# Gated-delta chunk inverse: the running transpose of T taken by PE transposes and ScalarE copies instead of a second matmul update, with the semaphore counts changed to match

A Trainium2 kernel in raw Bass, reviewed for correctness before it was run.

## The reference

~~~python
import math
import jax, jax.numpy as jnp
from jax import lax
import numpy as np
D_MODEL = 1024
BATCH = 1
SEQ = 128
DEPTH = 2
DEC_BATCH = 1
DEC_SEQ = 512
PAST_LEN = 128
GRID_W = 64
HEAD_DIM = 64
MIX_WIDTH = D_MODEL
GROUP_WIDTH = MIX_WIDTH // 4
N_HEADS_A = GROUP_WIDTH // HEAD_DIM
KV_HEADS_A = 2
Q_PER_KV = N_HEADS_A // KV_HEADS_A
N_HEADS_C = GROUP_WIDTH // HEAD_DIM
N_FOURIER_GROUPS = GROUP_WIDTH // HEAD_DIM
FOURIER_GROUP_DIM = HEAD_DIM
SHORT_CONV = 3
DELTA_CHUNK = 64
Q_BLOCK = 128
ROPE_THETA = 10000.0
D_FF = 2816
N_MOD = 9
EPS = 1e-6
SPLIT_SIZES = (N_HEADS_A * HEAD_DIM, KV_HEADS_A * HEAD_DIM, KV_HEADS_A * HEAD_DIM,
               GROUP_WIDTH, GROUP_WIDTH, GROUP_WIDTH,
               GROUP_WIDTH, GROUP_WIDTH, GROUP_WIDTH, GROUP_WIDTH,
               N_HEADS_C, N_HEADS_C, N_HEADS_C, N_HEADS_C,
               GROUP_WIDTH)
PROJ_WIDTH = sum(SPLIT_SIZES)
kernel_name = 'hybrid_diffusion_parallel_groups_step'
def split_cols(t):
    offs = [int(o) for o in np.cumsum(SPLIT_SIZES)[:-1]]
    return jnp.split(t, offs, axis=-1)
def rms_norm(x, g):
    x32 = x.astype(jnp.float32)
    y = x32 * lax.rsqrt(jnp.mean(x32 * x32, axis=-1, keepdims=True) + EPS)
    return (y * g.astype(jnp.float32)).astype(x.dtype)
def l2_norm(x):
    return x * lax.rsqrt(jnp.sum(x * x, axis=-1, keepdims=True) + EPS)
def rope_2d(x):
    L = x.shape[1]
    rows = L // GRID_W
    r, cl = jnp.meshgrid(jnp.arange(rows), jnp.arange(GRID_W), indexing='ij')
    pos_r = r.reshape(-1).astype(jnp.float32)
    pos_c = cl.reshape(-1).astype(jnp.float32)
    quarter = HEAD_DIM // 4
    half = HEAD_DIM // 2
    inv_freq = ROPE_THETA ** (-jnp.arange(quarter, dtype=jnp.float32) / quarter)
    def rot(xh, pos):
        ang = pos[:, None] * inv_freq[None, :]
        cos = jnp.cos(ang)[None, :, None, :].astype(x.dtype)
        sin = jnp.sin(ang)[None, :, None, :].astype(x.dtype)
        x1, x2 = xh[..., :quarter], xh[..., quarter:]
        return jnp.concatenate([x1 * cos - x2 * sin, x2 * cos + x1 * sin], axis=-1)
    return jnp.concatenate([rot(x[..., :half], pos_r), rot(x[..., half:], pos_c)], axis=-1)
def block_attention(q, k, v):
    Bn, Lq = q.shape[0], q.shape[1]
    nb = Lq // Q_BLOCK
    qb = jnp.moveaxis(q.reshape(Bn, nb, Q_BLOCK, KV_HEADS_A, Q_PER_KV, HEAD_DIM), 1, 0)
    scale = HEAD_DIM ** -0.5
    def one_block(qi):
        s = jnp.einsum('bqhgd,bkhd->bhgqk', qi, k).astype(jnp.float32) * scale
        p = jax.nn.softmax(s, axis=-1).astype(v.dtype)
        return jnp.einsum('bhgqk,bkhd->bqhgd', p, v)
    o = lax.map(one_block, qb)
    return jnp.moveaxis(o, 0, 1).reshape(Bn, Lq, N_HEADS_A * HEAD_DIM)
def depthwise_conv(u, w):
    K = w.shape[0]
    pad = K // 2
    L = u.shape[1]
    up = jnp.pad(u, ((0, 0), (pad, pad), (0, 0)))
    y = up[:, 0:L] * w[0]
    for j in range(1, K):
        y = y + up[:, j:j + L] * w[j]
    return y
def chunk_gated_delta(q, k, v, g, beta, s0):
    Bn, H, L, dk = q.shape
    dv = v.shape[-1]
    C = DELTA_CHUNK
    n = L // C
    q = q.reshape(Bn, H, n, C, dk)
    k = k.reshape(Bn, H, n, C, dk)
    v = v.reshape(Bn, H, n, C, dv)
    g = g.reshape(Bn, H, n, C)
    beta = beta.reshape(Bn, H, n, C)
    gc = jnp.cumsum(g, axis=-1)
    idx = jnp.arange(C)
    incl = idx[:, None] >= idx[None, :]
    strict = idx[:, None] > idx[None, :]
    decay = jnp.exp(jnp.where(incl, gc[..., :, None] - gc[..., None, :], -jnp.inf))
    kb = k * beta[..., None]
    vb = v * beta[..., None]
    lmat = jnp.where(strict, jnp.einsum('bhncd,bhnjd->bhncj', kb, k) * decay, 0.0)
    eye = jnp.eye(C, dtype=jnp.float32)
    t_inv = lax.linalg.triangular_solve(eye + lmat, jnp.broadcast_to(eye, lmat.shape),
                                        left_side=True, lower=True, unit_diagonal=True)
    u = t_inv @ vb
    w = t_inv @ (kb * jnp.exp(gc)[..., None])
    aqk = jnp.einsum('bhncd,bhnjd->bhncj', q, k) * decay
    qg = q * jnp.exp(gc)[..., None]
    kdec = k * jnp.exp(gc[..., -1:] - gc)[..., None]
    glast = jnp.exp(gc[..., -1])
    def step(S, xs):
        u_c, w_c, qg_c, aqk_c, kdec_c, gl = xs
        v_new = u_c - w_c @ S
        o_c = qg_c @ S + aqk_c @ v_new
        S = S * gl[..., None, None] + jnp.swapaxes(kdec_c, -1, -2) @ v_new
        return S, o_c
    xs = tuple(jnp.moveaxis(a, 2, 0) for a in (u, w, qg, aqk, kdec, glast))
    S, o = lax.scan(step, s0, xs)
    o = jnp.moveaxis(o, 0, 2).reshape(Bn, H, L, dv)
    return o, S
def gated_deltanet(qc, kc, vc, zc, beta_f, beta_b, a_f, a_b, conv_w, a_log, dt_bias, norm_g, s0):
    f32 = jnp.float32
    Bn, L, _ = qc.shape
    qkv = jax.nn.silu(depthwise_conv(jnp.concatenate([qc, kc, vc], axis=-1), conv_w).astype(f32))
    q, k, v = jnp.split(qkv, 3, axis=-1)
    def heads(t):
        return jnp.swapaxes(t.reshape(Bn, L, N_HEADS_C, HEAD_DIM), 1, 2)
    q = l2_norm(heads(q)) * HEAD_DIM ** -0.5
    k = l2_norm(heads(k))
    v = heads(v)
    decay_rate = jnp.exp(a_log.astype(f32))
    dtb = dt_bias.astype(f32)
    def gates(b_raw, a_raw, d):
        beta = jax.nn.sigmoid(b_raw.astype(f32))
        g = -decay_rate[d] * jax.nn.softplus(a_raw.astype(f32) + dtb[d])
        return jnp.swapaxes(beta, 1, 2), jnp.swapaxes(g, 1, 2)
    bf, gf = gates(beta_f, a_f, 0)
    bb, gb = gates(beta_b, a_b, 1)
    s0 = s0.astype(f32)
    o_f, s_f = chunk_gated_delta(q, k, v, gf, bf, s0[:, 0])
    def rev(t):
        return jnp.flip(t, axis=2)
    o_b, s_b = chunk_gated_delta(rev(q), rev(k), rev(v), rev(gb), rev(bb), s0[:, 1])
    o = jnp.swapaxes(o_f + rev(o_b), 1, 2)
    z = zc.astype(f32).reshape(Bn, L, N_HEADS_C, HEAD_DIM)
    o = rms_norm(o, norm_g) * jax.nn.silu(z)
    return o.reshape(Bn, L, GROUP_WIDTH).astype(qc.dtype), jnp.stack([s_f, s_b], axis=1)
def fourier_mix(xd):
    Bn, L, _ = xd.shape
    t = xd.astype(jnp.float32).reshape(Bn, L, N_FOURIER_GROUPS, FOURIER_GROUP_DIM)
    y = jnp.fft.fft2(t, axes=(1, 3), norm='ortho').real
    return y.reshape(Bn, L, GROUP_WIDTH).astype(xd.dtype)
def swiglu(h, w1, w3, w2):
    return (jax.nn.silu(h @ w1) * (h @ w3)) @ w2
def token_mix(h, lp, ctx):
    Bn, L, _ = h.shape
    (qa, ka, va, gate_b, gate_c, xb, qc, kc, vc, zc,
     beta_f, beta_b, a_f, a_b, xd) = split_cols(h @ lp['w_in'])
    qa = rms_norm(qa.reshape(Bn, L, N_HEADS_A, HEAD_DIM), lp['q_norm'])
    ka = rms_norm(ka.reshape(Bn, L, KV_HEADS_A, HEAD_DIM), lp['k_norm'])
    va = va.reshape(Bn, L, KV_HEADS_A, HEAD_DIM)
    if ctx is None:
        k_all, v_all = ka, va
        s0 = jnp.zeros((Bn, 2, N_HEADS_C, HEAD_DIM, HEAD_DIM), jnp.float32)
    else:
        k_ctx, v_ctx, s0 = ctx
        qa = rope_2d(qa)
        k_all = jnp.concatenate([jnp.swapaxes(k_ctx, 1, 2).astype(ka.dtype), rope_2d(ka)], axis=1)
        v_all = jnp.concatenate([jnp.swapaxes(v_ctx, 1, 2).astype(va.dtype), va], axis=1)
    o_a = block_attention(qa.reshape(Bn, L, KV_HEADS_A, Q_PER_KV, HEAD_DIM), k_all, v_all)
    o_b = gate_b * depthwise_conv(gate_c * xb, lp['conv_b_w'])
    o_c, s_end = gated_deltanet(qc, kc, vc, zc, beta_f, beta_b, a_f, a_b, lp['conv_c_w'],
                                lp['delta_a_log'], lp['delta_dt_bias'], lp['delta_norm'], s0)
    o_d = fourier_mix(xd)
    out = jnp.concatenate([o_a, o_b, o_c, o_d], axis=-1) @ lp['w_out']
    return out, jnp.swapaxes(ka, 1, 2), jnp.swapaxes(va, 1, 2), s_end.astype(h.dtype)
def trunk_layer(x, cond, lp, ctx):
    mod = (jax.nn.silu(cond) @ lp['mod_w'] + lp['mod_b'])[:, None, :]
    sh1, sc1, g1, shm, scm, gm, sh2, sc2, g2 = jnp.split(mod, N_MOD, axis=-1)
    h = rms_norm(x, lp['norm_ffn1']) * (1.0 + sc1) + sh1
    x = x + 0.5 * g1 * swiglu(h, lp['ffn1_w1'], lp['ffn1_w3'], lp['ffn1_w2'])
    h = rms_norm(x, lp['norm_mix']) * (1.0 + scm) + shm
    out, k_new, v_new, s_new = token_mix(h, lp, ctx)
    x = x + gm * out
    h = rms_norm(x, lp['norm_ffn2']) * (1.0 + sc2) + sh2
    x = x + 0.5 * g2 * swiglu(h, lp['ffn2_w1'], lp['ffn2_w3'], lp['ffn2_w2'])
    return x, k_new, v_new, s_new
def setup_inputs(seed: int = 0) -> dict:
    key = jax.random.key(seed)
    ks = jax.random.split(key, 32)
    f32 = jnp.float32
    def nrm(k, shape, scale):
        return jax.random.normal(k, shape, f32) * scale
    def gain(k, shape):
        return 1.0 + 0.02 * jax.random.normal(k, shape, f32)
    dt = jnp.exp(jax.random.uniform(ks[25], (DEPTH, 2, N_HEADS_C), f32,
                                    math.log(1e-3), math.log(0.1)))
    return {
        'x_prompt': nrm(ks[0], (BATCH, SEQ, D_MODEL), 1.0),
        'x_sample': nrm(ks[1], (DEC_BATCH, DEC_SEQ, D_MODEL), 1.0),
        'c': nrm(ks[2], (DEC_BATCH, D_MODEL), 1.0),
        'cache_k': nrm(ks[3], (DEC_BATCH, DEPTH, KV_HEADS_A, PAST_LEN, HEAD_DIM), 1.0),
        'cache_v': nrm(ks[4], (DEC_BATCH, DEPTH, KV_HEADS_A, PAST_LEN, HEAD_DIM), 1.0),
        'state_delta': nrm(ks[5], (DEC_BATCH, DEPTH, 2, N_HEADS_C, HEAD_DIM, HEAD_DIM), 0.1),
        'c_ctx': nrm(ks[6], (D_MODEL,), 1.0),
        'mod_w': nrm(ks[7], (DEPTH, D_MODEL, N_MOD * D_MODEL), D_MODEL ** -0.5),
        'mod_b': nrm(ks[8], (DEPTH, N_MOD * D_MODEL), 0.02),
        'norm_ffn1': gain(ks[9], (DEPTH, D_MODEL)),
        'norm_mix': gain(ks[10], (DEPTH, D_MODEL)),
        'norm_ffn2': gain(ks[11], (DEPTH, D_MODEL)),
        'ffn1_w1': nrm(ks[12], (DEPTH, D_MODEL, D_FF), D_MODEL ** -0.5),
        'ffn1_w3': nrm(ks[13], (DEPTH, D_MODEL, D_FF), D_MODEL ** -0.5),
        'ffn1_w2': nrm(ks[14], (DEPTH, D_FF, D_MODEL), D_FF ** -0.5),
        'ffn2_w1': nrm(ks[15], (DEPTH, D_MODEL, D_FF), D_MODEL ** -0.5),
        'ffn2_w3': nrm(ks[16], (DEPTH, D_MODEL, D_FF), D_MODEL ** -0.5),
        'ffn2_w2': nrm(ks[17], (DEPTH, D_FF, D_MODEL), D_FF ** -0.5),
        'w_in': nrm(ks[18], (DEPTH, D_MODEL, PROJ_WIDTH), D_MODEL ** -0.5),
        'w_out': nrm(ks[19], (DEPTH, MIX_WIDTH, D_MODEL), MIX_WIDTH ** -0.5),
        'q_norm': gain(ks[20], (DEPTH, HEAD_DIM)),
        'k_norm': gain(ks[21], (DEPTH, HEAD_DIM)),
        'conv_b_w': nrm(ks[22], (DEPTH, SHORT_CONV, GROUP_WIDTH), SHORT_CONV ** -0.5),
        'conv_c_w': nrm(ks[23], (DEPTH, SHORT_CONV, 3 * GROUP_WIDTH), SHORT_CONV ** -0.5),
        'delta_a_log': jnp.log(jax.random.uniform(ks[24], (DEPTH, 2, N_HEADS_C), f32, 1.0, 16.0)),
        'delta_dt_bias': dt + jnp.log(-jnp.expm1(-dt)),
        'delta_norm': gain(ks[26], (DEPTH, HEAD_DIM)),
        'final_norm': gain(ks[27], (D_MODEL,)),
    }
def reference(x_prompt, x_sample, c, cache_k, cache_v, state_delta, c_ctx,
              mod_w, mod_b, norm_ffn1, norm_mix, norm_ffn2,
              ffn1_w1, ffn1_w3, ffn1_w2, ffn2_w1, ffn2_w3, ffn2_w2,
              w_in, w_out, q_norm, k_norm, conv_b_w, conv_c_w,
              delta_a_log, delta_dt_bias, delta_norm, final_norm):
    yp = x_prompt
    ys = x_sample
    cond_ctx = c_ctx[None, :]
    k_list, v_list, s_list = [], [], []
    for l in range(DEPTH):
        lp = {
            'mod_w': mod_w[l], 'mod_b': mod_b[l],
            'norm_ffn1': norm_ffn1[l], 'norm_mix': norm_mix[l], 'norm_ffn2': norm_ffn2[l],
            'ffn1_w1': ffn1_w1[l], 'ffn1_w3': ffn1_w3[l], 'ffn1_w2': ffn1_w2[l],
            'ffn2_w1': ffn2_w1[l], 'ffn2_w3': ffn2_w3[l], 'ffn2_w2': ffn2_w2[l],
            'w_in': w_in[l], 'w_out': w_out[l], 'q_norm': q_norm[l], 'k_norm': k_norm[l],
            'conv_b_w': conv_b_w[l], 'conv_c_w': conv_c_w[l],
            'delta_a_log': delta_a_log[l], 'delta_dt_bias': delta_dt_bias[l],
            'delta_norm': delta_norm[l],
        }
        yp, k_l, v_l, s_l = trunk_layer(yp, cond_ctx, lp, None)
        k_list.append(k_l)
        v_list.append(v_l)
        s_list.append(s_l)
        ys, _, _, _ = trunk_layer(ys, c, lp, (cache_k[:, l], cache_v[:, l], state_delta[:, l]))
    y_prompt = rms_norm(yp, final_norm)
    y_sample = rms_norm(ys, final_norm)
    new_cache_k = jnp.stack(k_list, axis=1)
    new_cache_v = jnp.stack(v_list, axis=1)
    new_state_delta = jnp.stack(s_list, axis=1)
    return (y_prompt, y_sample, new_cache_k, new_cache_v, new_state_delta)
_drawn_inputs = setup_inputs
def setup_inputs(seed=0):
    import zlib
    import numpy as np
    out = dict(_drawn_inputs(seed))
    spreads = {}
    factors = {'cache_k': 4.942,
     'cache_v': 4.276,
     'norm_ffn1': 3.94,
     'norm_ffn2': 5.953,
     'q_norm': 33.438,
     'k_norm': 20.625,
     'delta_norm': 28.822,
     'final_norm': 29.081}
    for name, (base, spread) in spreads.items():
        noise = np.random.default_rng([zlib.crc32(name.encode()), seed]).standard_normal(out[name].shape)
        drawn = base * np.exp(spread * noise) if base else spread * noise
        out[name] = __import__('jax').numpy.asarray(drawn.astype(out[name].dtype))
    for name, factor in factors.items():
        out[name] = (out[name] * factor).astype(out[name].dtype)
    return out
~~~

## The kernel before

This version passed the check below.

Parts that the change does not touch are left out, as marked.

~~~python
from contextlib import ExitStack
import concourse.bass as bass
from concourse import mybir
F32 = mybir.dt.float32
F32R = mybir.dt.float32r
ALU = mybir.AluOpType
ACT = mybir.ActivationFunctionType
AX = mybir.AxisListType
P = 128
D = 1024
KC = D // P
DEPTH = 2
CTX, LAT = 128, 512
T = CTX + LAT
NT = T // P
FF = 2816
HEAD = 64
PROJ = 2576
NMOD = 9
MODC = NMOD * KC
EPS = 1e-6
BLK = 256
NB_FF = FF // BLK
NB_MOD = NMOD * D // BLK
MOD_STEPS = NB_MOD // 2
MOD_AHEAD = MOD_STEPS - (NB_FF - 1)
STREAMS = ((0, 0, CTX), (1, CTX, T))
HALVES = ((0, 320), (320, 640))
V_MODB, V_NORM, V_CONVB, V_CONVC, V_QN, V_KN, V_DN = 0, MODC, MODC + 24, MODC + 30, MODC + 48, MODC + 49, MODC + 50
V_ROWS = MODC + 51
C_QA, C_KA, C_VA, C_GB, C_GC, C_XB, C_QC, C_KC, C_VC, C_ZC, C_XD = 0, 2, 3, 4, 6, 8, 10, 12, 14, 16, 18
COL_ROWS = 2304
COL_XD = 2320
LEVELS = 7
TT_TILE = 2 * LEVELS - 1
NORMS = (C_QA, C_QA + 1, C_KA, C_KC, C_KC + 1, C_QC, C_QC + 1)
T_ID, T_ONE, T_MASK, T_NEG, T_TRI, T_SUM, T_BC, T_ROT = 0, 128, 256, 256 + 2 * LEVELS * 128, 0, 0, 0, 0
T_TRI = T_NEG + 256
T_SUM = T_TRI + 256
T_BC = T_SUM + 98
T_ROT = T_BC + 7 * 128
T_SC = T_ROT + 128
T_SEL = T_SC + 2
T_ALL = T_SEL + 2
U_COS, U_SIN, U_DFT, U_CL, U_SL, U_CC, U_SCX = 0, 512, 1024, 1280, 1280 + 2048, 1280 + 4096, 1280 + 4096 + 128
U_ALL = U_SCX + 128
RAW_FF1, RAW_MIX, RAW_FF2, RAW_LAYER = 0, 11, 16, 27
UN_FF1, UN_MIX = 0, 11
def un_ff2(u):
    return 15 if u == 3 else 16
def un_layer(u):
    return un_ff2(u) + NB_FF
OUT_BLOCKS = (1, 1, 2)
ACC_FF1, ACC_PROJ, ACC_OUT, ACC_FF2, ACC_LAYER = 0, 88, 110, 118, 206
class Event:
    def __init__(self, sem, per_layer, credit=0):
# ... lines 57 to 59 left out
def build(nc, a, tables, mixer_tables, outs):
    with ExitStack() as ctx:
        ps_all = ctx.enter_context(nc.psum_tensor("ps", [P, 4096], F32))
# ... lines 63 to 78 left out
        PT = PTt[:].rearrange("p (c t) -> p c t", c=21)
# ... lines 80 to 82 left out
        PS = PT[:, 20, :]
# ... lines 84 to 112 left out
        def dn(name, off, d, cols):
            return ar(f"{name}{d}", d * 6144 + off, cols)
        dd = []
        for d in range(2):
            f4 = lambda n, o: dn(n, o, d, 512).rearrange("p (h t) -> p h t", h=4)
            f2 = lambda n, o: dn(n, o, d, 256).rearrange("p (c t) -> p c t", c=2)
            dd.append(dict(E=f4("dE", 0), AQ=f4("dAQ", 512), LT=f4("dLT", 1024), B0=f4("dB0", 1536), B1=f4("dB1", 2048),
                           Y=f4("dY", 2560), T=f4("dT", 3072), TT=f4("dTT", 3584), kbg=f2("dkbg", 4096), vb=f2("dvb", 4352),
                           kdec=f2("dkdec", 4608), nwT=f2("dnwT", 4864), vnew=f2("dvnew", 5120), qg=f2("dqg", 5376),
                           kbT=f2("dkbT", 5632), kst=f2("dkst", 5888)))
            dd[d]["qst"] = f2("dqst", 2048)
        oC = PT[:, 0:2, :]
        ktok = PT[:, 4:6, :].rearrange("p c (t n) -> p c t n", t=NT)
# ... lines 126 to 139 left out
        G_BETA, G_G, G_GC, G_EG, G_BG, G_KD, G_EGL, G_T = range(8)
        def tcol(c, n=128):
            return tb[:, c:c + n]
        ident, ones = tcol(T_ID), tcol(T_ONE)
        mask = lambda d, lv: tcol(T_MASK + (d * LEVELS + lv) * 128)
        negm = lambda d: tcol(T_NEG + 128 * d)
        tri = lambda d: tcol(T_TRI + 128 * d)
# ... lines 147 to 154 left out
        def S(name):
            return ctx.enter_context(nc.semaphore(name))
# ... lines 157 to 172 left out
        sq_ready, sum_ready, ss_done, rt_ready = ev("sq_ready", 24), ev("sum_ready", 18), ev("ss_done", 3), ev("rt_ready", 6)
        t1_ready, hh_ready, h_ready = ev("t1_ready", 24), ev("hh_ready", 24), ev("h_ready", 24)
        sil_ready, gf_ready, gh_ready, g_ready = (ev(n, 4 * NB_FF) for n in ("sil_ready", "gf_ready", "gh_ready", "g_ready"))
        proj_done = ev("proj_done", 1)
        mt_in, dft_in, ft_in = ev("mt_in", 16 * 5), ev("dft_in", 16), ev("ft_in", 16)
        cv_ready, cv_used = ev("cv_ready", 6), ev("cv_used", 6)
        ob_ready, ob_hi = ev("ob_ready", 1), ev("ob_hi", 1)
        sq7_ready, nr_done, nq_ready, nrow_ready = (ev(n, 2) for n in ("sq7_ready", "nr_done", "nq_ready", "nrow_ready"))
        bc_done, bc_used = ev("bc_done", 9), ev("bc_used", 9)
        tr_done, tr_used, rot_done, roped = ev("tr_done", 1), ev("tr_used", 1), ev("rot_done", 3), ev("roped", 1)
        qs_ready = ev("qs_ready", 5)
        s_done, nmax_ready, p_exp, p_ready, pT_done, pT_used, pv_done = (ev(n, 20) for n in ("s_done", "nmax_ready", "p_exp", "p_ready", "pT_done", "pT_used", "pv_done"))
        pv_used = ev("pv_used", 10)
        f1_done, f1_used, f2_done, f_hi, f_lo = (ev(n, 2) for n in ("f1_done", "f1_used", "f2_done", "f_hi", "f_lo"))
        e_rows, rows_ready, e_ln = ev("e_rows", 1), ev("rows_ready", 1), ev("e_ln", 1)
        sp_x = ev("sp_x", 1)
        gt_done, gt_used, gc_done, gc_ready, gexp_ready, gcol_ready = (ev(n, 1) for n in ("gt_done", "gt_used", "gc_done", "gc_ready", "gexp_ready", "gcol_ready"))
        gr_done, gr_used, kv_done, kv_used = ev("gr_done", 1), ev("gr_used", 1), ev("kv_done", 4), ev("kv_used", 4)
        oz_ready = ev("oz_ready", 1)
        dv = [dict((n, ev(f"{n}{d}", k * NT)) for n, k in (
            ("bcast", 1), ("diff", 1), ("decay", 1), ("staged", 1), ("gram", 1), ("lt", 1), ("bm", LEVELS), ("b1", 1), ("tt", TT_TILE),
            ("y", LEVELS - 1), ("ye", LEVELS - 1), ("p1", LEVELS - 2), ("p2", LEVELS - 1), ("kb", 1),
            ("wt", 1), ("wte", 1), ("vn", 1), ("vne", 1), ("os", 1), ("ose", 1))) for d in range(2)]
        st_out = ev("st_out", 16 * 4)
        oc_ready, oc_gate, oc_hi, oc_lo = ev("oc_ready", 1), ev("oc_gate", 1), ev("oc_hi", 1), ev("oc_lo", 1, 1)
        kv_out = ev("kv_out", 32)
        fin_x, fin_t, fin_e = S("fin_x"), S("fin_t"), S("fin_e")
        block = ctx.enter_context(nc.Block())
        xrow = PTt[:, 0:NT * D].rearrange("p (t n) -> p t n", t=NT)
        fin_row = PTt[:, NT * D:2 * NT * D].rearrange("p (t n) -> p t n", t=NT)
        def raw_view(s, c, kind):
            if kind == "heads":
                return raw[s].rearrange("p (k g c n) -> p k g c n", k=KC, g=2, c=2)[:, :, :, c, :]
            if kind == "rows":
                return raw[s][:, c * 1024:(c + 1) * 1024]
            return raw[s].rearrange("p (k n) -> p k n", k=KC)[:, :, c * P:(c + 1) * P]
        def settle(eng):
            eng.sem_inc(settled, 1)
        def raw_count(l, s, use, extra=0):
            return l * (32 * RAW_LAYER + 16 * OUT_BLOCKS[s]) + (32 * (use + 1) + 16 * extra)
        def un_view(u, kind):
            if kind == "heads":
                return u.rearrange("p (k g n) -> p k g n", k=KC, g=2)
# ... lines 216 to 288 left out
        def _(pool):
# ... lines 290 to 303 left out
            with pool.Fori(0, DEPTH) as l:
# ... lines 305 to 350 left out
                def tile(n):
                    for lv in range(LEVELS):
                        for d in range(2):
# ... lines 354 to 356 left out
                            if lv >= 3:
                                pool.wait_ge(e["y"].sem, e["y"].at(l, (LEVELS - 1) * n + lv - 2))
                            if lv == 2:
                                pool.wait_ge(e["tt"].sem, e["tt"].at(l, TT_TILE * n + 2))
                            pool.tensor_tensor(b["B0" if lv % 2 == 0 else "B1"], b["LT"],
                                               mask(d, lv).rearrange("p (o n) -> p o n", o=1).to_broadcast([P, 4, 128]),
                                               ALU.mult).then_inc(e["bm"].sem, 1)
                tile(0)
                for d in range(2):
                    pool.wait_ge(dv[d]["ose"].sem, dv[d]["ose"].at(l, 1))
                settle(pool)
                for c in range(2):
# ... lines 369 to 377 left out
        def _(pe):
# ... lines 379 to 482 left out
            pe.wait_ge(st_in, 48)
            pe.transpose(bank(4, 128), vrow, ident).then_inc(cond_done, 1)
            pe.wait_ge(cond_ready, 1)
            for u in range(6):
# ... lines 487 to 489 left out
            with pe.Fori(0, DEPTH) as l:
                pe.wait_ge(vec_in, 16 * 12 * (l + 1))
                pe.wait_ge(acc_used.sem, acc_used.at(l, 0))
                pe.transpose(bank(6, 128), vrow, ident).then_inc(vecT_done.sem, 1)
                with pe.Fori(0, MOD_AHEAD) as i:
                    modulation_rows(l, i)
# ... lines 496 to 563 left out
                for t in range(1, NT):
                    pe.transpose(bank(0, 128, (t - 1) * 128), PT[:, C_VA, t * P:(t + 1) * P], ident)
                pe.transpose(bank(1, 128, 0), PT[:, C_VA, 0:P], ident)
                pe.transpose(bank(1, 128, 128), PT[:, C_KA, 0:P], ident)
                pe.transpose(bank(1, 128, 256), ckr, ident).then_inc(tr_done.sem, 1)
                for n, c in enumerate((C_QA, C_QA + 1, C_KA)):
                    fp32(bank((2, 3, 6)[n]), tcol(T_ROT), PT[:, c, CTX:T]).then_inc(rot_done.sem, 1)
# ... lines 571 to 573 left out
                def attend(n, latent):
# ... lines 575 to 586 left out
                    def turn(k):
# ... lines 588 to 590 left out
                        for t in range(5 if latent else 1):
                            mm = pe.transpose(tiles5(4)[:, t, :], pexp[:, k % 2, t * P:(t + 1) * P], ident)
                        mm.then_inc(pT_done.sem, 1)
                    def values(k):
# ... lines 595 to 616 left out
                for t in range(NT):
                    pe.transpose(bank(0, 8, 8 * t), PS[0:8, t * P:(t + 1) * P], ident[0:8, 0:8])
                for t in range(NT):
                    mm = pe.transpose(bank(2, 8, 8 * t), PS[32:40, t * P:(t + 1) * P], ident[32:40, 32:40])
                mm.then_inc(gt_done.sem, 1)
                for k, (chunk) in enumerate((C_KC, C_KC + 1, C_VC, C_VC + 1)):
                    if k >= 2:
                        pe.wait_ge(kv_used.sem, kv_used.at(l, k - 1))
                    for t in range(NT):
                        mm = pe.transpose(tiles5((4, 6)[k % 2])[:, t, :], PT[:, chunk, t * P:(t + 1) * P], ident)
                    mm.then_inc(kv_done.sem, 1)
                pe.wait_ge(gt_used.sem, gt_used.at(l, 1))
# ... lines 629 to 632 left out
                for t in range(NT):
                    mm = pe.transpose(tiles5(2)[0:8, t, :], gk(G_GC)[:, t, :], ident)
                mm.then_inc(gr_done.sem, 1)
                pe.wait_ge(gr_used.sem, gr_used.at(l, 1))
# ... lines 637 to 641 left out
                def delta(tiles, n, St):
                    cols = [bass.ds(t * P, P) for t in tiles]
                    h4 = lambda d, b: bank(4 * d + b).rearrange("p (h t) -> p h t", h=4)
                    h2 = lambda d, b: bank(4 * d + b, 256).rearrange("p (c t) -> p c t", c=2)
                    for d in range(2):
                        e = dv[d]
                        if not (isinstance(n, int) and n == 0):
                            pe.wait_ge(e["ose"].sem, e["ose"].at(l, n))
                            settle(pe)
                        for h in range(4):
                            r = 4 * d + h
                            fp32(h4(d, 0)[:, h, :], ident[0:8, r:r + 1].to_broadcast([8, P]), gcr[:, cols[d]])
                        for c in range(2):
                            sel = tb[0:8, T_BC + 128 * (2 * d + c):T_BC + 128 * (2 * d + c) + 128]
                            fp32(bank(4 * d + 1, 128, 128 * c), sel, er[:, cols[d]])
                            mm = fp32(bank(4 * d + 1, 128, 256 + 128 * c), sel, PS[0:8, cols[d]])
                        mm.then_inc(e["bcast"].sem, 1)
                    for d in range(2):
                        b, e = dd[d], dv[d]
                        pe.wait_ge(e["staged"].sem, e["staged"].at(l, n + 1))
                        for h in range(4):
                            g, c = 64 * (h % 2), h // 2
                            fp32(bank(4 * d + 2 + h % 2, P, c * P), b["kst"][g:g + 64, c, :], b["qst"][g:g + 64, c, :])
                            mm = fp32(bank(4 * d + 2 + h % 2, P, 256 + c * P), b["kst"][g:g + 64, c, :], b["kbT"][g:g + 64, c, :])
                        mm.then_inc(e["gram"].sem, 1)
                    for d in range(2):
                        b, e = dd[d], dv[d]
                        pe.wait_ge(e["bm"].sem, e["bm"].at(l, LEVELS * n + 1))
                        pe.wait_ge(e["diff"].sem, e["diff"].at(l, n + 1))
                        for h in range(4):
                            mm = fp32(h4(d, 0)[:, h, :], b["B0"][:, h, :], ident)
                        mm.then_inc(e["b1"].sem, 1)
                    for lv in range(1, LEVELS):
                        for d in range(2):
                            b, e = dd[d], dv[d]
                            pe.wait_ge(e["bm"].sem, e["bm"].at(l, LEVELS * n + lv + 1))
                            pe.wait_ge(e["tt"].sem, e["tt"].at(l, TT_TILE * n + 2 * lv - 1))
                            if lv == 1:
                                pe.wait_ge(e["lt"].sem, e["lt"].at(l, n + 1))
                            for h in range(4):
                                mm = fp32(h4(d, 1)[:, h, :], b["B0" if lv % 2 == 0 else "B1"][:, h, :], b["T"][:, h, :])
                            mm.then_inc(e["y"].sem, 1)
                        for d in range(2):
                            b, e = dd[d], dv[d]
                            pe.wait_ge(e["ye"].sem, e["ye"].at(l, (LEVELS - 1) * n + lv))
                            pe.wait_ge(e["tt"].sem, e["tt"].at(l, TT_TILE * n + 2 * lv))
                            if lv < LEVELS - 1:
                                for h in range(4):
                                    mm = fp32(h4(d, 2)[:, h, :], b["TT"][:, h, :], b["Y"][:, h, :])
                                mm.then_inc(e["p1"].sem, 1)
                            for h in range(4):
                                mm = fp32(h4(d, 3)[:, h, :], b["Y"][:, h, :], b["TT"][:, h, :])
                            mm.then_inc(e["p2"].sem, 1)
                    for d in range(2):
                        b, e = dd[d], dv[d]
                        pe.wait_ge(e["kb"].sem, e["kb"].at(l, n + 1))
                        pe.wait_ge(e["tt"].sem, e["tt"].at(l, TT_TILE * n + TT_TILE))
                        for h in range(4):
                            g, c = 64 * (h % 2), h // 2
                            mm = fp32(h2(d, 0)[g:g + 64, c, :], b["kbg"][:, c, g:g + 64], b["TT"][:, h, :])
                        mm.then_inc(e["wt"].sem, 1)
                    for d in range(2):
                        b, e = dd[d], dv[d]
                        pe.wait_ge(e["wte"].sem, e["wte"].at(l, n + 1))
                        for c in range(2):
                            fp32(h2(d, 1)[:, c, :], b["nwT"][:, c, :], St[:, d, c, :])
                            for g in range(2):
                                mm = fp32(bank(4 * d + 1, 64, 128 * c + 64 * g), b["TT"][:, 2 * c + g, :], b["vb"][:, c, 64 * g:64 * g + 64],
                                          False, True, loose=True)
                        mm.then_inc(e["vn"].sem, 1)
                    for d in range(2):
                        b, e = dd[d], dv[d]
                        pe.wait_ge(e["vne"].sem, e["vne"].at(l, n + 1))
                        for c in range(2):
# ... lines 716 to 725 left out
                for d in range(2):
                    pe.wait_ge(dv[d]["ose"].sem, dv[d]["ose"].at(l, NT))
                head_norm_rows(1, 2)
                head_norm_spread(1, 2)
# ... lines 730 to 740 left out
            for t in range(NT):
                for q in range(2):
# ... lines 743 to 746 left out
                    for c in range(4):
                        mm = pe.transpose(bank(n % 4, 128, c * 128), xT[:, 4 * q + c, t * P:(t + 1) * P], ident)
                    mm.then_inc(fin_t, 1)
                    n += 1
        @block.scalar
        def _(act):
            def hi_part(l, s, c, use, un_use, kind, extra=0):
                u = 2 * s + c
                act.wait_ge(raw_full[s], raw_count(l, s, use, extra))
                act.wait_ge(unit_done[u].sem, unit_done[u].at(l, un_use))
                act.copy(un_view(un[u][0], kind), raw_view(s, c, kind)).then_inc(hi_done[u].sem, 1)
            def squares(l, st, c):
                if c >= 2:
# ... lines 760 to 772 left out
            def modulation(l, n):
                act.wait_ge(mod_free[1].sem, mod_free[1].at(l, n + 1))
                act.wait_ge(mcol_done.sem, mcol_done.at(l, n))
                act.copy(mrow, mod_rows).then_inc(mrow_ready.sem, 1)
            def feed_forward(l, f, ahead=None):
                ub_ = [0] * 6 if f == 0 else [un_ff2(u) for u in range(6)]
# ... lines 779 to 785 left out
                def chunk(i, c, more, q=0):
# ... lines 787 to 789 left out
                    act.wait_ge(gf_ready.sem, gf_ready.at(l, n + 1))
                    act.copy(gh[:, bass.ds(2 * (i % 2) + c, 1), :].rearrange("p o t -> p (o t)"), gf[:, c, :]).then_inc(gh_ready.sem, 1)
                    if f == 0 and c == 0 and not (isinstance(i, int) and i == 0):
                        modulation(l, i + (MOD_AHEAD - 1))
# ... lines 794 to 815 left out
            for n in range(0, 10, 2):
                act.wait_ge(xt_done, n + 1)
                t, q = n // 2, n % 2
                act.copy(xT[:, 4 * q:4 * q + 4, t * P:(t + 1) * P], bank(n % 4).rearrange("p (c t) -> p c t", c=4)).then_inc(xt_used, 1)
                act.wait_ge(xt_used, n + 2)
            act.wait_ge(cond_done, 1)
# ... lines 822 to 831 left out
            with act.Fori(0, DEPTH) as l:
# ... lines 833 to 838 left out
                def evac(q, c, s, use):
                    u = 2 * s + c
                    act.wait_ge(unit_done[u].sem, unit_done[u].at(l, UN_MIX + use + 1))
                    act.copy(PT[:, bass.ds(q, 1), :].rearrange("p o t -> p (o t)"), pair(2 + c)).then_inc(acc_used.sem, 1)
                feed_forward(l, 0, lambda: hi_cols(0, 0, 0, kind="heads"))
                norm(l, 1)
# ... lines 845 to 852 left out
                act.wait_ge(unit_done[2].sem, unit_done[2].at(l, UN_MIX + 4))
                act.copy(PS[0:64, :], pair(2)[0:64, :]).then_inc(acc_used.sem, 1)
                act.drain().then_inc(acc_used.sem, 1)
                act.drain().then_inc(proj_done.sem, 1)
                def fourier_features(c):
                    act.wait_ge(f1_done.sem, f1_done.at(l, c + 1))
                    if c:
                        act.wait_ge(f2_done.sem, f2_done.at(l, c))
                    act.copy(xcs, ps_all[:, 2816:4096].rearrange("p (t n) -> p t n", t=5)).then_inc(f1_used.sem, 1)
                def fourier_tokens(c):
                    act.wait_ge(f2_done.sem, f2_done.at(l, c + 1))
                    act.copy(hh[:, 6 + c, :].rearrange("p (t n) -> p t n", t=5), tiles5(4)).then_inc(f_hi.sem, 1)
                for n in range(3):
                    act.activation(sq7[:, n, :], PT[:, NORMS[n], :], ACT.Square)
# ... lines 867 to 883 left out
                act.wait_ge(ob_ready.sem, ob_ready.at(l, 1))
                act.copy(hh[:, 2:4, :], PT[:, C_GB:C_GB + 2, :]).then_inc(ob_hi.sem, 1)
                fourier_tokens(1)
                act.wait_ge(tr_done.sem, tr_done.at(l, 1))
                act.copy(vtok[:, 1:5, :], bank(0).rearrange("p (t n) -> p t n", t=4))
                act.copy(vtok[:, 5, :], bank(1, 128))
                act.copy(kct, bank(1, 128, 128))
                act.copy(kall[:, 0:P], bank(1, 128, 256)).then_inc(tr_used.sem, 1)
                def attend(n, latent):
                    w = T if latent else P
# ... lines 894 to 898 left out
                    def out(k):
                        act.wait_ge(pT_done.sem, pT_done.at(l, 4 * n + k + 1))
                        if latent:
                            act.copy(pTs, tiles5(4)).then_inc(pT_used.sem, 1)
                        else:
                            act.copy(pTs[:, 0, :], tiles5(4)[:, 0, :]).then_inc(pT_used.sem, 1)
                    exps(0)
                    exps(1)
# ... lines 907 to 922 left out
                act.activation(PT[32:40, 9, :], PT[32:40, 9, :], ACT.Ln, bias=ones[32:40, 0:1]).then_inc(e_ln.sem, 1)
                for k in range(4):
                    act.wait_ge(kv_done.sem, kv_done.at(l, k + 1))
                    act.copy((ktok, vtokc)[k // 2][:, k % 2], tiles5((4, 6)[k % 2])).then_inc(kv_used.sem, 1)
                act.wait_ge(gc_ready.sem, gc_ready.at(l, 1))
                act.activation(gk(G_EG), gk(G_GC), ACT.Exp)
                act.activation(gk(G_KD), gk(G_T), ACT.Exp)
                act.activation(gk(G_EGL), bank(1, 40, 40).rearrange("p (t e) -> p t e", t=NT), ACT.Exp).then_inc(gexp_ready.sem, 1)
                act.wait_ge(gr_done.sem, gr_done.at(l, 1))
                act.copy(gcr.rearrange("p (t n) -> p t n", t=5), tiles5(2)[0:8])
                act.activation(er.rearrange("p (t n) -> p t n", t=5), tiles5(2)[0:8], ACT.Exp).then_inc(gr_used.sem, 1)
                def delta(n):
                    for d in range(2):
                        b, e = dd[d], dv[d]
                        act.wait_ge(e["diff"].sem, e["diff"].at(l, n + 1))
                        act.activation(b["E"], b["E"], ACT.Exp).then_inc(e["decay"].sem, 1)
                    for lv in range(1, LEVELS):
                        for d in range(2):
                            b, e = dd[d], dv[d]
                            act.wait_ge(e["y"].sem, e["y"].at(l, (LEVELS - 1) * n + lv))
                            act.copy(b["Y"], bank(4 * d + 1).rearrange("p (h t) -> p h t", h=4)).then_inc(e["ye"].sem, 1)
                    for d in range(2):
                        b, e = dd[d], dv[d]
                        act.wait_ge(e["wt"].sem, e["wt"].at(l, n + 1))
                        act.mul(b["nwT"], bank(4 * d, 256).rearrange("p (c t) -> p c t", c=2), -1.0).then_inc(e["wte"].sem, 1)
                    for d in range(2):
                        b, e = dd[d], dv[d]
                        act.wait_ge(e["vn"].sem, e["vn"].at(l, n + 1))
                        act.copy(b["vnew"], bank(4 * d + 1, 256).rearrange("p (c t) -> p c t", c=2)).then_inc(e["vne"].sem, 1)
                delta(0)
                with act.Fori(1, NT) as i:
                    delta(i)
                act.wait_ge(oc_ready.sem, oc_ready.at(l, 1))
                act.activation(PT[:, 4:6, :], oC, ACT.Square).then_inc(sq7_ready.sem, 1)
                act.wait_ge(nr_done.sem, nr_done.at(l, 2))
                act.activation(PT[0:14, 9, :], pair(0)[0:14, :], ACT.Sqrt, bias=tb[0:14, T_SC + 1:T_SC + 2],
                               scale=1.0 / HEAD).then_inc(nq_ready.sem, 1)
                act.wait_ge(oc_gate.sem, oc_gate.at(l, 1))
                act.copy(hh[:, 4:6, :], oC).then_inc(oc_hi.sem, 1)
                for j in range(4):
                    s, use = (2, 0, 1, 2)[j], (3, 4, 4, 4)[j]
                    for c in range(2):
                        hi_cols(s, use, use - 1 if 2 * s + c == 3 else use, (c,), extra=j // 3 + 1)
# ... lines 966 to 974 left out
        def _(ve):
            def lo_part(l, s, c, un_use, kind, frees):
                u = 2 * s + c
                ve.wait_ge(hi_done[u].sem, hi_done[u].at(l, un_use + 1))
                ve.tensor_tensor(un_view(un[u][1], kind), raw_view(s, c, kind), un_view(un[u][0], kind).bitcast(F32),
                                 ALU.subtract).then_inc(split_full[u].sem, 1)
                if frees:
                    ve.drain().then_inc(raw_free[s].sem, 1)
# ... lines 983 to 999 left out
            def norm(l, st):
# ... lines 1001 to 1007 left out
                for c in range(KC):
                    ve.wait_ge(hh_ready.sem, hh_ready.at(l, 8 * st + c + 1))
                    for s, lo, hi in STREAMS:
                        i = ve.scalar_tensor_tensor(hl[:, c, lo:hi], t1[:, c % 2, lo:hi], modT[:, 24 * st + c, s:s + 1],
                                                    hh[:, c, lo:hi].bitcast(F32), ALU.add, ALU.subtract)
                    i.then_inc(h_ready.sem, 1)
                    if c + 2 < KC:
# ... lines 1015 to 1021 left out
            def feed_forward(l, f, ahead=None):
# ... lines 1023 to 1035 left out
                def gated_lo(i, c):
# ... lines 1037 to 1039 left out
                    ve.tensor_tensor(gl[:, g, :].rearrange("p o t -> p (o t)"), gf[:, c, :],
                                     gh[:, g, :].rearrange("p o t -> p (o t)").bitcast(F32), ALU.subtract).then_inc(g_ready.sem, 1)
                def down(i, between=None):
                    for o in range(KC):
# ... lines 1044 to 1100 left out
            with ve.Fori(0, DEPTH) as l:
# ... lines 1102 to 1130 left out
                def fourier_lo(c):
                    ve.wait_ge(f_hi.sem, f_hi.at(l, c + 1))
                    ve.tensor_tensor(hl[:, 6 + c, :].rearrange("p (t n) -> p t n", t=5), tiles5(4),
                                     hh[:, 6 + c, :].rearrange("p (t n) -> p t n", t=5).bitcast(F32), ALU.subtract).then_inc(f_lo.sem, 1)
                for n in range(6):
                    if n >= 2:
# ... lines 1137 to 1157 left out
                ve.wait_ge(ob_hi.sem, ob_hi.at(l, 1))
                ve.tensor_tensor(hl[:, 2:4, :], PT[:, C_GB:C_GB + 2, :], hh[:, 2:4, :].bitcast(F32), ALU.subtract)
                fourier_lo(1)
                ve.wait_ge(mt_in.sem, mt_in.at(l, 80))
# ... lines 1162 to 1169 left out
                def attend(n, t, latent):
# ... lines 1171 to 1184 left out
                    def heads_out(c):
# ... lines 1186 to 1189 left out
                        ve.drain()
                        ve.tensor_tensor(hl[:, c, bass.ds(t * P, P)], o, hs.bitcast(F32), ALU.subtract).then_inc(pv_used.sem, 1)
                    peak(0)
                    peak(1)
# ... lines 1194 to 1217 left out
                ve.drain()
                ve.tensor_tensor(gk(G_T), bank(1, 40, 40).rearrange("p (t e) -> p t e", t=NT), gk(G_GC), ALU.subtract)
                ve.drain()
                ve.tensor_scalar(gk(G_T), gk(G_T), 0.0, None, ALU.min).then_inc(gc_ready.sem, 1)
# ... lines 1222 to 1227 left out
                def delta(tiles, n, St):
                    cols = [bass.ds(t * P, P) for t in tiles]
                    ds1 = [bass.ds(t, 1) for t in tiles]
                    b4 = lambda d, k: bank(4 * d + k).rearrange("p (h t) -> p h t", h=4)
                    id4 = ident.rearrange("p (o n) -> p o n", o=1).to_broadcast([P, 4, P])
                    def col(k, d, h, p0=0, p1=P):
                        c = gsm[p0:p1, 40 * k:40 * k + 40].rearrange("p (t e) -> p t e", t=NT)
                        return c[:, ds1[d], 4 * d + h:4 * d + h + 1].rearrange("p o e -> p (o e)")
                    for d in range(2):
                        b, e = dd[d], dv[d]
                        ve.wait_ge(e["bcast"].sem, e["bcast"].at(l, n + 1))
                        settle(ve)
                        for h in range(4):
                            i = ve.scalar_tensor_tensor(b["E"][:, h, :], b4(d, 0)[:, h, :], col(G_GC, d, h), negm(d), ALU.subtract, ALU.min)
                        i.then_inc(e["diff"].sem, 1)
                        bb = bank(4 * d + 1).rearrange("p (k c t) -> p k c t", k=2, c=2)
# ... lines 1244 to 1247 left out
                    for d in range(2):
                        b, e = dd[d], dv[d]
                        ve.wait_ge(e["decay"].sem, e["decay"].at(l, n + 1))
                        ve.wait_ge(e["gram"].sem, e["gram"].at(l, n + 1))
                        gram = ps_all[:, (4 * d + 2) * 512:(4 * d + 4) * 512].rearrange("p (g k c t) -> p k c g t", g=2, k=2, c=2)
                        cg = lambda x: x.rearrange("p (c g) t -> p c g t", c=2)
                        ve.tensor_tensor(cg(b["LT"]), gram[:, 1], cg(b["E"]), ALU.mult).then_inc(e["lt"].sem, 1)
                        ve.tensor_tensor(cg(b["AQ"]), gram[:, 0], cg(b["E"]), ALU.mult)
                    for d in range(2):
                        b, e = dd[d], dv[d]
                        ve.wait_ge(e["b1"].sem, e["b1"].at(l, n + 1))
                        ve.tensor_tensor(b["T"], id4, b4(d, 0), ALU.subtract).then_inc(e["tt"].sem, 1)
                        ve.tensor_tensor(b["TT"], id4, b["B0"], ALU.subtract).then_inc(e["tt"].sem, 1)
                        for src, k, dst in ((ktok, G_BG, "kbg"), (vtokc, G_BETA, "vb"), (ktok, G_KD, "kdec")):
                            g = gk(k)[:, ds1[d], 4 * d:4 * d + 4].rearrange("p o h -> p (o h)").rearrange("p (c g u) -> p c g u", c=2, g=2)
                            i = ve.tensor_tensor(b[dst].rearrange("p c (g n) -> p c g n", g=2),
                                                 src[:, :, ds1[d], :].rearrange("p c o n -> p c (o n)").rearrange("p c (g n) -> p c g n", g=2),
                                                 g.to_broadcast([P, 2, 2, HEAD]), ALU.mult)
                        i.then_inc(e["kb"].sem, 1)
                    for lv in range(1, LEVELS):
                        for d in range(2):
                            b, e = dd[d], dv[d]
                            if lv < LEVELS - 1:
                                ve.wait_ge(e["p1"].sem, e["p1"].at(l, (LEVELS - 2) * n + lv))
                                ve.tensor_tensor(b["T"], b["T"], b4(d, 2), ALU.subtract).then_inc(e["tt"].sem, 1)
                            ve.wait_ge(e["p2"].sem, e["p2"].at(l, (LEVELS - 1) * n + lv))
                            ve.tensor_tensor(b["TT"], b["TT"], b4(d, 3), ALU.subtract).then_inc(e["tt"].sem, 1)
                    for d in range(2):
                        b, e = dd[d], dv[d]
                        ve.wait_ge(e["os"].sem, e["os"].at(l, n + 1))
                        ve.tensor_tensor(oC[:, :, cols[d]], oC[:, :, cols[d]], bank(4 * d + 2, 256).rearrange("p (c t) -> p c t", c=2), ALU.add)
                        for c in range(2):
                            for g in range(2):
                                r = slice(64 * g, 64 * g + 64)
                                sv = St[r, d, c, r]
                                i = ve.scalar_tensor_tensor(sv, sv, col(G_EGL, d, 2 * c + g, 64 * g, 64 * g + 64),
                                                            ps_all[r, (4 * d + 3) * 512 + 128 * c + 64 * g:(4 * d + 3) * 512 + 128 * c + 64 * g + 64],
                                                            ALU.mult, ALU.add)
                        i.then_inc(e["ose"].sem, 1)
                        ve.drain()
                delta((0, 0), 0, Sctx)
                ve.wait_ge(st_in, 48 + 64 * (l + 1))
                settle(ve)
                with ve.Fori(1, NT) as i:
                    delta((i, NT - i), i, Slat)
                ve.drain().then_inc(oc_ready.sem, 1)
                ve.wait_ge(nq_ready.sem, nq_ready.at(l, 2))
                ve.reciprocal(PT[0:14, 8, :], PT[0:14, 9, :]).then_inc(nrow_ready.sem, 1)
# ... lines 1296 to 1300 left out
                ve.wait_ge(oc_hi.sem, oc_hi.at(l, 1))
                ve.tensor_tensor(hl[:, 4:6, :], oC, hh[:, 4:6, :].bitcast(F32), ALU.subtract).then_inc(oc_lo.sem, 1)
                for j in range(4):
                    s, use = (2, 0, 1, 2)[j], (3, 4, 4, 4)[j]
# ... lines 1305 to 1329 left out
def _tables():
# ... lines 1331 to 1335 left out
    j, i = p[:, None], p[None, :]
    for lv in range(LEVELS):
        n = 2 ** lv
        m = ((i // (2 * n)) == (j // (2 * n))) & (j // n % 2 == 0) & (i // n % 2 == 1)
        tb[:, T_MASK + lv * P:T_MASK + (lv + 1) * P] = m
        tb[:, T_MASK + (LEVELS + lv) * P:T_MASK + (LEVELS + lv + 1) * P] = m.T
    tb[:, T_NEG:T_NEG + P] = np.where(i >= j, 0, -1e30)
    tb[:, T_NEG + P:T_NEG + 2 * P] = np.where(i <= j, 0, -1e30)
# ... lines 1344 to 1386 left out
_INS = ["x_prompt", "x_sample", "c", "cache_k", "cache_v", "state_delta", "c_ctx", "mod_w", "mod_b", "norm_ffn1", "norm_mix",
        "norm_ffn2", "ffn1_w1", "ffn1_w3", "ffn1_w2", "ffn2_w1", "ffn2_w3", "ffn2_w2", "w_in", "w_out", "q_norm", "k_norm",
        "conv_b_w", "conv_c_w", "delta_a_log", "delta_dt_bias", "delta_norm", "final_norm"]
_OUTS = [(1, CTX, D), (1, LAT, D), (1, DEPTH, 2, CTX, HEAD), (1, DEPTH, 2, CTX, HEAD), (1, DEPTH, 2, 4, HEAD, HEAD)]
def kernel(**inputs):
# ... lines 1392 to 1396 left out
    for name in _INS:
        arrays[name] = np.ascontiguousarray(inputs[name])
        args[name] = nc.dram_tensor(name, arrays[name].shape, F32, kind="ExternalInput").ap()
    extra = []
    for name, value in zip(("tables", "mixer_tables"), _tables()):
        arrays[name] = value
        extra.append(nc.dram_tensor(name, value.shape, F32, kind="ExternalInput").ap())
    outs = [nc.dram_tensor(f"out{i}", shape, F32, kind="ExternalOutput").ap() for i, shape in enumerate(_OUTS)]
# ... lines 1405 to 1408 left out
~~~

## The change

The level-by-level triangular inverse keeps both T and its transpose TT. This version stops updating TT with its own matmul and VectorE subtraction at the middle levels. At levels 2 to 6 the PE transposes the current T into bank 4d+3 and ScalarE copies it to TT, while the Y product is also being evacuated. Only the last level still forms TT by matmul and subtraction, and the first `B0` transpose becomes a real PE transpose.

~~~diff
--- before.py
+++ after.py
@@ -31,9 +31,10 @@
 C_QA, C_KA, C_VA, C_GB, C_GC, C_XB, C_QC, C_KC, C_VC, C_ZC, C_XD = 0, 2, 3, 4, 6, 8, 10, 12, 14, 16, 18
 COL_ROWS = 2304
 COL_XD = 2320
 LEVELS = 7
-TT_TILE = 2 * LEVELS - 1
+TT_TILE = LEVELS + 1
+YE_TILE = 2 * LEVELS - 3
 NORMS = (C_QA, C_QA + 1, C_KA, C_KC, C_KC + 1, C_QC, C_QC + 1)
 T_ID, T_ONE, T_MASK, T_NEG, T_TRI, T_SUM, T_BC, T_ROT = 0, 128, 256, 256 + 2 * LEVELS * 128, 0, 0, 0, 0
 T_TRI = T_NEG + 256
 T_SUM = T_TRI + 256
@@ -190,9 +191,9 @@
         gr_done, gr_used, kv_done, kv_used = ev("gr_done", 1), ev("gr_used", 1), ev("kv_done", 4), ev("kv_used", 4)
         oz_ready = ev("oz_ready", 1)
         dv = [dict((n, ev(f"{n}{d}", k * NT)) for n, k in (
             ("bcast", 1), ("diff", 1), ("decay", 1), ("staged", 1), ("gram", 1), ("lt", 1), ("bm", LEVELS), ("b1", 1), ("tt", TT_TILE),
-            ("y", LEVELS - 1), ("ye", LEVELS - 1), ("p1", LEVELS - 2), ("p2", LEVELS - 1), ("kb", 1),
+            ("y", LEVELS - 1), ("ye", YE_TILE), ("p1", LEVELS - 2), ("p2", LEVELS - 1), ("kb", 1),
             ("wt", 1), ("wte", 1), ("vn", 1), ("vne", 1), ("os", 1), ("ose", 1))) for d in range(2)]
         st_out = ev("st_out", 16 * 4)
         oc_ready, oc_gate, oc_hi, oc_lo = ev("oc_ready", 1), ev("oc_gate", 1), ev("oc_hi", 1), ev("oc_lo", 1, 1)
         kv_out = ev("kv_out", 32)
@@ -668,31 +669,39 @@
                         b, e = dd[d], dv[d]
                         pe.wait_ge(e["bm"].sem, e["bm"].at(l, LEVELS * n + 1))
                         pe.wait_ge(e["diff"].sem, e["diff"].at(l, n + 1))
                         for h in range(4):
-                            mm = fp32(h4(d, 0)[:, h, :], b["B0"][:, h, :], ident)
+                            mm = pe.transpose(h4(d, 0)[:, h, :], b["B0"][:, h, :], ident)
                         mm.then_inc(e["b1"].sem, 1)
                     for lv in range(1, LEVELS):
                         for d in range(2):
                             b, e = dd[d], dv[d]
                             pe.wait_ge(e["bm"].sem, e["bm"].at(l, LEVELS * n + lv + 1))
-                            pe.wait_ge(e["tt"].sem, e["tt"].at(l, TT_TILE * n + 2 * lv - 1))
+                            pe.wait_ge(e["tt"].sem, e["tt"].at(l, TT_TILE * n + (lv + 1 if lv > 1 else 1)))
                             if lv == 1:
                                 pe.wait_ge(e["lt"].sem, e["lt"].at(l, n + 1))
                             for h in range(4):
                                 mm = fp32(h4(d, 1)[:, h, :], b["B0" if lv % 2 == 0 else "B1"][:, h, :], b["T"][:, h, :])
                             mm.then_inc(e["y"].sem, 1)
                         for d in range(2):
                             b, e = dd[d], dv[d]
-                            pe.wait_ge(e["ye"].sem, e["ye"].at(l, (LEVELS - 1) * n + lv))
-                            pe.wait_ge(e["tt"].sem, e["tt"].at(l, TT_TILE * n + 2 * lv))
+                            if lv > 1:
+                                for h in range(4):
+                                    mm = pe.transpose(h4(d, 3)[:, h, :], b["T"][:, h, :], ident)
+                                mm.then_inc(e["p2"].sem, 1)
+                        for d in range(2):
+                            b, e = dd[d], dv[d]
+                            pe.wait_ge(e["ye"].sem, e["ye"].at(l, YE_TILE * n + (2 * lv - 1)))
+                            if lv == 1:
+                                pe.wait_ge(e["tt"].sem, e["tt"].at(l, TT_TILE * n + 2))
                             if lv < LEVELS - 1:
                                 for h in range(4):
                                     mm = fp32(h4(d, 2)[:, h, :], b["TT"][:, h, :], b["Y"][:, h, :])
                                 mm.then_inc(e["p1"].sem, 1)
-                            for h in range(4):
-                                mm = fp32(h4(d, 3)[:, h, :], b["Y"][:, h, :], b["TT"][:, h, :])
-                            mm.then_inc(e["p2"].sem, 1)
+                            else:
+                                for h in range(4):
+                                    mm = fp32(h4(d, 3)[:, h, :], b["Y"][:, h, :], b["TT"][:, h, :])
+                                mm.then_inc(e["p2"].sem, 1)
                     for d in range(2):
                         b, e = dd[d], dv[d]
                         pe.wait_ge(e["kb"].sem, e["kb"].at(l, n + 1))
                         pe.wait_ge(e["tt"].sem, e["tt"].at(l, TT_TILE * n + TT_TILE))
@@ -940,8 +949,13 @@
                         for d in range(2):
                             b, e = dd[d], dv[d]
                             act.wait_ge(e["y"].sem, e["y"].at(l, (LEVELS - 1) * n + lv))
                             act.copy(b["Y"], bank(4 * d + 1).rearrange("p (h t) -> p h t", h=4)).then_inc(e["ye"].sem, 1)
+                        for d in range(2):
+                            b, e = dd[d], dv[d]
+                            if lv > 1:
+                                act.wait_ge(e["p2"].sem, e["p2"].at(l, (LEVELS - 1) * n + lv - 1))
+                                act.copy(b["TT"], bank(4 * d + 3).rearrange("p (h t) -> p h t", h=4)).then_inc(e["ye"].sem, 1)
                     for d in range(2):
                         b, e = dd[d], dv[d]
                         act.wait_ge(e["wt"].sem, e["wt"].at(l, n + 1))
                         act.mul(b["nwT"], bank(4 * d, 256).rearrange("p (c t) -> p c t", c=2), -1.0).then_inc(e["wte"].sem, 1)
@@ -1269,10 +1283,11 @@
                             b, e = dd[d], dv[d]
                             if lv < LEVELS - 1:
                                 ve.wait_ge(e["p1"].sem, e["p1"].at(l, (LEVELS - 2) * n + lv))
                                 ve.tensor_tensor(b["T"], b["T"], b4(d, 2), ALU.subtract).then_inc(e["tt"].sem, 1)
-                            ve.wait_ge(e["p2"].sem, e["p2"].at(l, (LEVELS - 1) * n + lv))
-                            ve.tensor_tensor(b["TT"], b["TT"], b4(d, 3), ALU.subtract).then_inc(e["tt"].sem, 1)
+                            else:
+                                ve.wait_ge(e["p2"].sem, e["p2"].at(l, (LEVELS - 1) * n + lv))
+                                ve.tensor_tensor(b["TT"], b["TT"], b4(d, 3), ALU.subtract).then_inc(e["tt"].sem, 1)
                     for d in range(2):
                         b, e = dd[d], dv[d]
                         ve.wait_ge(e["os"].sem, e["os"].at(l, n + 1))
                         ve.tensor_tensor(oC[:, :, cols[d]], oC[:, :, cols[d]], bank(4 * d + 2, 256).rearrange("p (c t) -> p c t", c=2), ALU.add)
~~~

## The check

The check is the build for the chip, then a run in the instruction-level simulator with its race detector on. The run must end, and the outputs must be finite and agree with the reference within bounds. The ways it can end:

A. it passes
B. a data race: two accesses to the same memory (SBUF, PSUM or DRAM) that nothing orders, a PSUM bank conflict among them
C. a semaphore race: a wait that different increments can meet, or an increment or clear that is not ordered with a wait and can change what the wait sees
D. deadlock or hang: instructions wait on each other for ever, whether the build finds the cycle, the simulator stops, or the run times out
E. NaN or inf turns up in an output or on the way
F. wrong values: finite, but they differ from the reference by more than the check allows
G. a read of memory that was never written or still holds another tile's data, or an access out of bounds
H. the build refuses the kernel: no space, an operand or instruction that the hardware rules do not allow, or a check of the builder such as low-precision accumulation
I. the chip stops the program with an error

## The review, before the run

**Algebra.** `Y = B.T @ T`, and p1 is `TT.T @ Y`. Level lv therefore needs TT equal to the transpose of T after level lv-1. At level 1, VectorE's `id4 - B0` and `id4 - B0.T` supply that pair. At levels 2 to 6 the PE transposes T before any p1 of that level (level 6 has none), so VectorE has not yet changed it. At level 6, `Y.T @ TT` is subtracted from the fresh TT, which gives the final transpose. No level is skipped.

**`tt` counts (VectorE only).** Two initial increments, five T updates and one final TT make 8 = `LEVELS + 1`. T after level k is count k+2. The y matmul at level lv waits for `lv + 1`, which is 3 at lv=2 and 7 at lv=6; lv=1 waits for 1. The wt wait for `TT_TILE * n + TT_TILE` is the final TT. The Pool wait for `TT_TILE * n + 2` still means that both the PE and VectorE have finished with B0.

**`ye` counts (ScalarE only).** Six Y copies and five TT copies make 11 = `2 * LEVELS - 3`. After level lv the count is 2lv-1, which the PE awaits before p1. The event is declared with `YE_TILE`, so the layer stride `YE_TILE * NT` agrees.

**`p2` counts (PE only).** Five transposes and one final matmul make 6 = `LEVELS - 1`. ScalarE waits for lv-1 (1 to 5) and VectorE waits for 6 at the last level. The sixth increment follows the PE's wait for `ye` 11, so ScalarE's wait for 5 cannot be overrun. `y`, `p1` and `bm` keep their counts.

**TT, now written by two engines.** This place deserves the least trust.
- VectorE's initial write reaches ScalarE's first write through tt → PE → p2.
- ScalarE overwrites TT at level lv only after that level's transposes. In PE order these follow p1 of level lv-1, the last reader.
- VectorE's last in-place update waits for p2 6. The PE issues that after waiting for ScalarE's level-6 copy.
- In the next tile, VectorE rewrites TT after `b1`, which follows wt and vn on the PE.

**T.** The transposes have no wait of their own. The preceding `for d` loop has already waited for both directions' `tt`. VectorE overwrites T after p1 of that level, and p1 follows the transposes on the PE.

**Y.** ScalarE overwrites Y after `y` of level lv, which follows p1 of level lv-1.

**Bank 4d+3.** It holds the gram first. VectorE's LT and AQ reads precede the T update of level 1, so the first transpose, gated by count 3, comes after them. Each later transpose follows the `ye` wait that covers ScalarE's copy from the bank. The final matmul follows `ye` 11, and VectorE reads the result after p2 6. No PSUM collision is left; the PSUM page of the Trainium skill makes any two engines in one bank and quadrant at the same time such a collision.

**Banks 4d+1 and 4d+2.** The next y and vn writes come after the Y copy is known through `ye`. The next p1 comes after VectorE's T increment. The two directions use different banks throughout.

**Bank 4d.** The `B0` transpose keeps the `bm` and `diff` waits and the `b1` increment.

**Deadlock.** Per level the PE issues both y products and both transposes before waiting for `ye`. ScalarE consumes y, y, p2, p2 in that order. VectorE waits only for p1 at levels 1 to 5. Pool waits for y of level lv-2. No cycle forms, at the static tile 0 or in the `Fori(1, NT)` trips.

**Build.** Input, identity and PSUM output are fp32, 128×128 per head. The same form is used for `PT` chunks elsewhere, for example `pe.transpose(tiles5((4, 6)[k % 2])[:, t, :], ...)`. The output slices are those the earlier matmuls used.

**Uninitialised reads and numerics.** T is fully written before each transpose, and each ScalarE copy reads four freshly written heads. TT becomes a copy of T's transpose rather than a separately rounded product, so accuracy should not get worse. Later users of banks 4d and 4d+3 start new groups, and bank 4d+3 still ends the levels with a matmul.

Chances: A 93%, B 2.5%, C 0.5%, D 1%, E 0.5%, F 1%, G 0.5%, H 0.8%, I 0.2%.

Forecast: A

## The result

The version passed the check.

## Which parts matter

Each of these was run through the same check:

- the change without its part at lines 672 to 678 (from `mm = fp32(h4(d, 0)[:, h, :], b["B0"][:, h, :], ident)`) of the kernel before: deadlocked ("DeadlockException: Deadlock detected! / simulate(): machine quiescent with 29 timeline(s) still parked — deadlock: /   core 0 I-3116: parked on DeviceAcquire { device: Engine { engine: PE, component: WAIT_STAGE }, role: OTHER, parts: DeviceParts { mask: 65535, mode: 0 } }")
- the change without its part at lines 686 to 687 (from `pe.wait_ge(e["ye"].sem, e["ye"].at(l, (LEVELS - 1) * n + lv))`) of the kernel before: deadlocked ("DeadlockException: Deadlock detected! / simulate(): machine quiescent with 27 timeline(s) still parked — deadlock: /   core 0 I-3096: parked on DeviceAcquire { device: Engine { engine: PE, component: WAIT_STAGE }, role: OTHER, parts: DeviceParts { mask: 65535, mode: 0 } }")
- the change without its part at lines 944 to 1274 (from `for d in range(2):`) of the kernel before: deadlocked ("DeadlockException: Deadlock detected! / simulate(): machine quiescent with 42 timeline(s) still parked — deadlock: /   core 0 I-3086: parked on DeviceAcquire { device: Engine { engine: PE, component: WAIT_STAGE }, role: OTHER, parts: DeviceParts { mask: 65535, mode: 0 } }")

## Why

**The new wait counts on T decide whether the PE can start a level.** VectorE now raises `tt` twice at the start, once per T update at levels 1 to 5, and once for the final TT, which makes 8. T after level k is therefore count k+2, and `TT_TILE * n + (lv + 1 if lv > 1 else 1)` asks for exactly that.

The run without the part at lines 672 to 678 restores `2 * lv - 1`. In the first tile, level 3 then asks for 5 while only 4 increments can have come. In PE order that wait precedes level 3's p1, and VectorE's fifth increment waits for that p1. The count explains the reported deadlock.

**TT must be fresh when p1 reads it.** The PE transposes T after the y loop, raises `p2`, and then waits for `YE_TILE * n + (2 * lv - 1)`. ScalarE raises `ye` for Y and then for TT, so at level 2 the Y copy is count 2 and the TT copy is count 3. A wait of plain `lv` would be met by the Y copy alone, and p1 could read TT while ScalarE writes it (not run by itself).

The run without lines 686 to 687 drops the transposes and also restores the `ye` wait of plain `lv` and a `tt` wait of `2 * lv`. At level 2 of the first tile that asks for 4, and the count stands at 3. The wait precedes level 2's p1 on the PE, and VectorE's next increment needs that p1. ScalarE also parks, because level 2's `p2` never comes. It deadlocked.

**VectorE had to stop consuming `p2` at every level.** The run without lines 944 to 1274 drops ScalarE's TT copies and keeps the old VectorE loop. The missing copies alone would leave the PE's wait for `ye` 3 at level 2 unmet, but by the code the VectorE loop stops first. VectorE updates T for direction 0 at level 1 and then waits for that direction's first `p2`.

The PE issues that `p2` only after both y products of level 2. The y of direction 1 waits for `tt` 3, which VectorE would raise after its parked wait. PE and VectorE wait for each other, which agrees with the reported deadlock.

**TT has two writers, but a chain orders them.**
- VectorE's initial TT precedes tt 2, which the PE awaits at level 1. The PE's `p2` at level 2 releases ScalarE's first overwrite.
- Each ScalarE overwrite follows that level's transposes, which follow the previous level's p1, the last reader.
- VectorE's final subtraction waits for `p2` 6. The PE issues it after `ye` 11, ScalarE's last copy. Had VectorE waited for 5, only the transpose would have been covered and ScalarE's copy could still be running (not run).

**Bank 4d+3.** VectorE's gram reads precede its level-1 T update, and both y waits for count 3 precede the first transposes. Each later transpose follows the previous level's `ye` wait, which covers the copy out of the bank.

**T itself.** VectorE changes T at a level only after that level's p1, which the PE issues after the transposes. Reversing those two PE groups with their waits as they stand would park the PE at level 2, because p1's wait for `ye` 3 needs the copy that the transposes release (not run).

**What stays open.** All three runs with a part left out ended in a deadlock, so none isolates data order or values. They do not test the `B0` transpose by itself, ScalarE's copies apart from the VectorE loop, the `else` around the final `p2`, or either constant alone. The passing run is what covers races and values. No timing is shown, so whether the change is faster is open.

## On a chip

A simulator pass leaves open whether the ordering of banks 4d+1 to 4d+3 holds in time on a chip, where the Trainium skill's PSUM page says that two engines in one bank and quadrant at the same time raise an error and can spoil data instead of stalling. That page also says that PE transposes write the input dtype uncast, which supports copying fp32 T exactly. No chip run is shown.

## The review in hindsight

The review was right. The deciding step was the counting: 8 for `tt`, 11 for `ye`, 6 for `p2`, each matched to its waits. It was joined with the chain for TT, "VectorE's last in-place update waits for p2 6. The PE issues that after waiting for ScalarE's level-6 copy."

The three runs with a part left out agree with its deadlock paragraph. With old counts, or with the old VectorE loop, PE and VectorE stop against each other. The statement "VectorE waits only for p1 at levels 1 to 5" names the property whose loss explains where the third run first stops; that run also lacked ScalarE's TT copies.

It called TT the place of least trust. Those runs deadlocked first and never got as far as testing all of TT's order.

## What to carry to other kernels

When a step moves from one engine to another, recount every semaphore that either engine raises and rewrite each wait from the new order of increments. Here each of three parts left at its old form gave a deadlock. For every wait on those semaphores, changed or not, check in code order that the increment it needs does not depend on something the waiting engine issues later. Where a semaphore counts two kinds of event, check that the awaited number covers the event that is needed.
